# A change to a kernel

A Trainium2 kernel in Tile. Each change is traced through the code before it is run; then its result is given, and at the end why.

## The inputs

From the reference program:

~~~python
D_MODEL = 2048
BATCH = 1
SEQ = 256
DEPTH = 2
N_A = DEPTH // 2
N_B = DEPTH - N_A
POOL_WINDOWS = (2, 4, 8, 16)
N_POOL_GROUPS = len(POOL_WINDOWS)
POOL_GROUP = D_MODEL // N_POOL_GROUPS
N_DIFF_HEADS = D_MODEL // 256
DIFF_HEAD_DIM = D_MODEL // N_DIFF_HEADS // 2
V_HEAD_DIM = 2 * DIFF_HEAD_DIM
ROT_DIM = DIFF_HEAD_DIM // 4
ROPE_THETA = 500000.0
Q_BLOCK = 128
D_FF = -(-8 * D_MODEL // (3 * 256)) * 256
EPS = 1e-6
kernel_name = "yoco_pool_diffattn_hybrid"
_drawn_inputs = setup_inputs
def setup_inputs(seed: int = 0) -> dict:
    key = jax.random.key(seed)
    ks = jax.random.split(key, 20)
    f32 = jnp.float32
    D = D_MODEL
    def gain(k, shape):
        return 1.0 + 0.05 * jax.random.normal(k, shape, f32)
    return {
        "x": jax.random.normal(ks[0], (BATCH, SEQ, D), f32),
        "norm_mix_pre": gain(ks[1], (DEPTH, D)),
        "norm_mix_post": gain(ks[2], (DEPTH, D)),
        "norm_ffn_pre": gain(ks[3], (DEPTH, D)),
        "norm_ffn_post": gain(ks[4], (DEPTH, D)),
        "w_pool": jax.random.normal(ks[5], (N_A, N_POOL_GROUPS, POOL_GROUP, POOL_GROUP), f32) * POOL_GROUP ** -0.5,
        "pool_scale": 1.0 + 0.1 * jax.random.normal(ks[6], (N_A, D), f32),
        "kv_norm": gain(ks[7], (D,)),
        "w_kv": jax.random.normal(ks[8], (D, 2 * D), f32) * D ** -0.5,
        "w_q": jax.random.normal(ks[9], (N_B, D, D), f32) * D ** -0.5,
        "lambda_q1": 0.1 * jax.random.normal(ks[10], (N_B, DIFF_HEAD_DIM), f32),
        "lambda_k1": 0.1 * jax.random.normal(ks[11], (N_B, DIFF_HEAD_DIM), f32),
        "lambda_q2": 0.1 * jax.random.normal(ks[12], (N_B, DIFF_HEAD_DIM), f32),
        "lambda_k2": 0.1 * jax.random.normal(ks[13], (N_B, DIFF_HEAD_DIM), f32),
        "subln_gain": gain(ks[14], (N_B, V_HEAD_DIM)),
        "w_o": jax.random.normal(ks[15], (N_B, D, D), f32) * D ** -0.5,
        "w_ffn_gate": jax.random.normal(ks[16], (DEPTH, D, D_FF), f32) * D ** -0.5,
        "w_ffn_up": jax.random.normal(ks[17], (DEPTH, D, D_FF), f32) * D ** -0.5,
        "w_ffn_down": jax.random.normal(ks[18], (DEPTH, D_FF, D), f32) * D_FF ** -0.5,
    }
def setup_inputs(seed=0):
    import zlib
    import numpy as np
    out = dict(_drawn_inputs(seed))
    spreads = {}
    factors = {}
    for name, (base, spread) in spreads.items():
        noise = np.random.default_rng([zlib.crc32(name.encode()), seed]).standard_normal(out[name].shape)
        drawn = base * np.exp(spread * noise) if base else spread * noise
        out[name] = __import__('jax').numpy.asarray(drawn.astype(out[name].dtype))
    for name, factor in factors.items():
        out[name] = (out[name] * factor).astype(out[name].dtype)
    return out
~~~

## The kernel

This version passes the check below. Parts that the changes do not touch are left out, as marked.

~~~python
import math
from contextlib import ExitStack
import numpy as np
import concourse.bass as bass
import concourse.tile as tile
from concourse import mybir
from concourse.masks import make_identity
from concourse._compat import with_exitstack
F32 = mybir.dt.float32
F32R = mybir.dt.float32r
I32 = mybir.dt.int32
AF = mybir.ActivationFunctionType
ALU = mybir.AluOpType
AX = mybir.AxisListType
PSUM = bass.MemoryType.PSUM
P = 128
D = 2048
S = 256
NT = D // P
DFF = 5632
FT = DFF // P
NH = 8
HD = 128
VD = 256
ROT = 32
CB = 512
KC = 2
AHEAD = 3
RAWS = 11
LEAD = 8
QT = 4
SETS = 4
SLOTS = 68
def seven(i):
    return True
HASTE = 200
WINDOWS = (2, 4, 8, 16)
EPS = 1e-6
SPAN = 144
LAMBDA_INIT = 0.8 - 0.6 * math.exp(-0.3 * 1)
SCALE = HD ** -0.5
MASKED = -1e30
LAM = 5 * NT + 2
NCOL = LAM + 4
RSQRT_SEED = float(0x5F3759DF)
@with_exitstack
def yoco_kernel(ctx: ExitStack, tc: tile.TileContext, ins, out):
    nc = tc.nc
    const = ctx.enter_context(tc.tile_pool(name="const", bufs=1))
    hlp = ctx.enter_context(tc.tile_pool(name="hlp", bufs=SLOTS))
    wp = ctx.enter_context(tc.tile_pool(name="wp", bufs=3))
    tmp = ctx.enter_context(tc.tile_pool(name="tmp", bufs=2))
    tiny = ctx.enter_context(tc.tile_pool(name="tiny", bufs=2))
    dram = ctx.enter_context(tc.tile_pool(name="dram", bufs=1, space=bass.MemoryType.DRAM))
    psm = ctx.enter_context(tc.tile_pool(name="psm", bufs=6, space=PSUM))
    pss = ctx.enter_context(tc.tile_pool(name="pss", bufs=2, space=PSUM))
    count = [0]
    def uid(s):
        count[0] += 1
        return f"{s}_{count[0]}"
    def slot(dtype=F32):
        return hlp.tile([P, 512], dtype, tag="hl", name=uid("hl"))
    def bank():
        return psm.tile([P, 512], F32, tag="mm", name=uid("mm"))
    def side():
        return pss.tile([P, 512], F32, tag="ms", name=uid("ms"))
    def half(tag="h", bufs=4):
        return tmp.tile([P, 256], F32, tag=tag, name=uid(tag), bufs=bufs)
    def small(n, tag, dtype=F32, bufs=2):
        return tiny.tile([P, n], dtype, tag=tag, name=uid(tag), bufs=bufs)
    xrow = [[slot() for _ in range(4)] for _ in range(2)]
    x_in = ins["x"][0]
    for c in range(4):
        for tb in range(2):
            nc.sync.dma_start(xrow[tb][c], x_in[tb * P:(tb + 1) * P, c * CB:(c + 1) * CB])
    band = []
    for i in range(2):
        band.append(slot()[:, :2 * (SPAN + 16)].rearrange("p (g u) -> p g u", g=2))
        nc.sync.dma_start(band[i], ins["band"][:, 2 * i:2 * i + 2, :])
    cols = const.tile([P, NCOL], F32, name="cols")
    nc.gpsimd.dma_start(cols, ins["cols"])
    ident = const.tile([P, P], F32, name="ident")
    make_identity(nc, ident)
    ones = const.tile([P, P], F32, name="ones")
    nc.gpsimd.memset(ones, 1.0)
    eps = const.tile([P, 1], F32, name="eps")
    nc.vector.memset(eps, EPS)
    mask = const.tile([P, 2 * P], F32, name="mask")
# ... lines 89 to 95 left out
    def piece(w, r, c0):
        pieces.append(w[r:r + KC * P, c0:c0 + CB].rearrange("(kt p) n -> p kt n", p=P))
        return len(pieces) - 1
    def plan_block(w, rows, c0):
        for r in range(0, rows, KC * P):
            plan.append(("split", piece(w, r, c0)))
    def plan_plain(w0, c0, w1, c1):
        for r in range(0, D, KC * P):
            for w, c in ((w0, c0), (w1, c1)):
                plan.append(("split", piece(w, r, c)))
    def plan_seven(w, c0, c1):
# ... lines 107 to 109 left out
        def at(r0, c):
            return [piece(w, r0 + i * KC * P, c) for i in range(n)]
# ... lines 112 to 118 left out
        t1 = [("t1", key, i) for i in range(n)]
        early = [("sum", t1[i], b11[i], b12[i], True, False) for i in range(n)]
        early += [("sum", b12[i], b12[i], b22[i], False, False) for i in range(n)]
        place = len(plan)
        for i, e in enumerate(early):
            plan.insert(place - (len(early) - i) - 1, e) if place > 2 * len(early) else plan.append(e)
        t2 = [("sum", b11[i], t1[i], b22[i], False, False) for i in range(n)]
        t4 = [("sum", b21[i], b11[i], b21[i], False, True) for i in range(n)]
        body = []
        body += [("split", b11[i]) for i in range(n)]
# ... lines 129 to 142 left out
    LEFT = (FT - 4 * SETS) // KC
    ORDER = []
# ... lines 145 to 174 left out
    PAIRS = (DFF // CB - 1) // 2
    def plan_ffn(l):
        w_g, w_u = ins["w_ffn_gate"][l], ins["w_ffn_up"][l]
        plan_plain(w_g, 2 * PAIRS * CB, w_u, 2 * PAIRS * CB)
        for i in range(PAIRS):
            for n, w in enumerate((w_g, w_u)):
                if seven(2 * i + n):
                    plan_seven(w, 2 * i * CB, (2 * i + 1) * CB)
                else:
                    plan_plain(w, 2 * i * CB, w, (2 * i + 1) * CB)
        plan_down(ins["w_ffn_down"][l])
# ... lines 186 to 205 left out
    ready = []
# ... lines 207 to 209 left out
    def load_weights(upto):
        while loaded[0] < min(upto, len(by_turn)):
            i = by_turn[loaded[0]]
            raw = wp.tile([P, KC, CB], F32, tag="wr", name=uid("wr"), bufs=RAWS)
            nc.sync.dma_start(raw, pieces[i])
            raws[i] = raw
            loaded[0] += 1
    gate = [None, None]
    def behind(i, ins):
        if gate[i] is not None:
            tc.add_manual_dep(
                ins.ins, gate[i].ins.name,
                mybir.DependencyInfo(mybir.DependencyClass.NoSync, mybir.DependencyReason.DATA), reason="queue")
    def taken(i):
        uses[i] -= 1
        got = raws[i]
        if not uses[i]:
            del raws[i]
        return got
    def stage_weights(upto):
        while len(ready) < upto and staged[0] < len(plan):
            op = plan[staged[0]]
            staged[0] += 1
            for i in (op[1:2] if op[0] == "split" else op[2:4]):
                if isinstance(i, int):
                    load_weights(turns_of[i] + 1)
            if op[0] == "sum":
                _, to, a, b, new, by_dma = op
                if new:
                    raws[to] = wp.tile([P, KC, CB], F32, tag="wr", name=uid("wr"), bufs=RAWS)
                dst, x0, x1 = taken(to), taken(a), taken(b)
                if by_dma:
                    nc.gpsimd.dma_start(dst, x0 if b == to else x1, accum_op=ALU.add)
                else:
                    behind(1, nc.vector.tensor_tensor(out=dst, in0=x0, in1=x1, op=ALU.add))
            else:
                src = taken(op[1])
                wh = wp.tile([P, KC, CB], F32R, tag="wh", name=uid("wh"), bufs=AHEAD + 1)
                wl = wp.tile([P, KC, CB], F32R, tag="wl", name=uid("wl"), bufs=AHEAD + 1)
                behind(0, nc.scalar.copy(wh, src))
                behind(1, nc.vector.tensor_tensor(out=wl, in0=src, in1=wh.bitcast(F32), op=ALU.subtract))
                ready.append((wh, wl))
            load_weights(loaded_for(staged[0]))
    seen = [0]
    met = [0]
    def loaded_for(step):
        while met[0] < step:
            op = plan[met[0]]
            met[0] += 1
            for i in (op[1:2] if op[0] == "split" else op[2:4]):
                if isinstance(i, int):
                    seen[0] = max(seen[0], turns_of[i] + 1)
        return seen[0] + LEAD
    used = [0]
    def take_weights():
        i = used[0]
        used[0] += 1
        got = ready[i]
        ready[i] = None
        return got
    def next_weights():
        stage_weights(used[0] + 1 + AHEAD)
        return take_weights()
    later = []
    def nothing():
        pass
    def run_later(n=1):
        for _ in range(min(n, len(later))):
            later.pop(0)()
    def parts(xs, k, tb):
        if isinstance(xs[k], tuple):
            c = (k % 2) * S + tb * P
            return xs[k][0][:, c:c + P], xs[k][1][:, c:c + P]
        return xs[k][:, tb * P:(tb + 1) * P], xs[k][:, S + tb * P:S + (tb + 1) * P]
    def triple(ps, x, w, j, first, last):
        nc.tensor.matmul(ps, x[0], w[0][:, j, :], start=first, stop=False, skip_group_check=True)
        nc.tensor.matmul(ps, x[0], w[1][:, j, :], start=False, stop=False, skip_group_check=True)
        nc.tensor.matmul(ps, x[1], w[0][:, j, :], start=False, stop=last, skip_group_check=True)
    def group_plain(xs, feed=None, pace=lambda k0: 1, ahead=None):
        ps = [[bank() for _ in range(2)] for _ in range(2)]
        def product(tb, c, k0, w):
            for j in range(KC):
                k = k0 + j
                triple(ps[tb][c], parts(xs, k, tb), w, j, k == 0, k == NT - 1)
# ... lines 294 to 310 left out
        for k0 in range(k1, NT, KC):
            if feed is not None:
                feed(k0)
            for c in range(2):
                w = next_weights()
                for tb in range(2):
                    product(tb, c, k0, w)
                run_later(pace(k0))
        return [[lambda tb=tb, c=c: ps[tb][c] for c in range(2)] for tb in range(2)]
    def group_seven(xs, mix, pace=1):
        x, y = bank(), bank()
        z = v = None
        def product(ps, side_of, first, n=QT):
            for k0 in range(0, n, KC):
                w = next_weights()
                for j in range(KC):
                    triple(ps, side_of(k0 + j), w, j, first and k0 + j == 0, False)
                run_later(pace)
        def keep(ps):
            s = slot()
            with tc.high_priority(offset=HASTE):
                nc.scalar.copy(s, ps)
            return s
        def of(name):
            hi, lo = mix[name]
            return lambda k: (hi[:, k * P:(k + 1) * P], lo[:, k * P:(k + 1) * P])
        product(x, lambda k: parts(xs, k, 0), True)
        u1 = keep(x)
        product(y, lambda k: parts(xs, QT + k, 0), True)
        product(x, of("s2"), False)
        u2 = keep(x)
        z = bank()
        product(z, of("s1"), True)
        d = slot()
        with tc.high_priority(offset=HASTE):
            nc.vector.tensor_tensor(out=d, in0=z, in1=u2, op=ALU.subtract)
        product(x, of("s3"), False)
        u3 = keep(x)
        v = bank()
        product(v, of("s4"), True)
        product(x, lambda k: parts(xs, QT + k, 1), False)
        ps = [[y, v], [x, z]]
        for k0 in range(2 * QT, NT, KC):
            for c in range(2):
                w = next_weights()
                for tb in range(2):
                    for j in range(KC):
                        k = k0 + j
                        triple(ps[tb][c], parts(xs, k, tb), w, j, False, k == NT - 1)
                run_later(pace)
        def sum_of(ps, other, op):
            def get():
                s = slot()
                with tc.high_priority(offset=HASTE):
                    nc.vector.tensor_tensor(out=s, in0=ps, in1=other, op=op)
                return s
            return get
        return [
            [sum_of(y, u1, ALU.add), sum_of(v, d, ALU.add)],
            [lambda: x, sum_of(z, u3, ALU.subtract)],
        ]
    def block_r(xs, done, feed=None, tail=0, ps=None, k_from=0, pace=1):
        fresh = ps is None
        if fresh:
            ps = [bank() for _ in range(2)]
        end = len(xs) - 1
        def product(tb, k0, w):
            for j in range(KC):
                k = k0 + j
                triple(ps[tb], parts(xs, k, tb), w, j, fresh and k == 0, k == end)
        tail *= KC
        for k0 in range(k_from, len(xs) - tail, KC):
            if feed is not None:
                feed(k0)
            w = next_weights()
            for tb in range(2):
                product(tb, k0, w)
            run_later(pace)
        if tail:
            k1 = len(xs) - tail
            ws = []
            stage_weights(used[0] + AHEAD + 1)
            for k0 in range(k1, len(xs), KC):
                if feed is not None:
                    feed(k0)
                ws.append(take_weights())
                product(0, k0, ws[-1])
            done(0, ps[0])
            for i, w in enumerate(ws):
                product(1, k1 + i * KC, w)
                if i + 1 < len(ws):
                    stage_weights(used[0] + i + 1)
            done(1, ps[1])
        else:
            for tb in range(2):
                done(tb, ps[tb])
    def split(dst, src, gain):
        hi, lo = dst[:, :S], dst[:, S:]
        if gain is None:
            i0 = nc.scalar.copy(hi, src)
            i1 = nc.vector.tensor_tensor(out=lo, in0=src, in1=hi.bitcast(F32), op=ALU.subtract)
        else:
            i0 = nc.scalar.mul(hi, src, gain)
            i1 = nc.vector.scalar_tensor_tensor(
                out=lo, in0=src, scalar=gain, in1=hi.bitcast(F32), op0=ALU.mult, op1=ALU.subtract)
        return i0, i1
    def rsqrt(src, scale, base=None, first=False):
        n = src.shape[1]
        a = small(n, "rs_a")
        if base is None:
            nc.vector.tensor_scalar(out=a, in0=src, scalar1=scale, scalar2=EPS, op0=ALU.mult, op1=ALU.add)
        else:
            nc.vector.scalar_tensor_tensor(out=a, in0=src, scalar=scale, in1=base, op0=ALU.mult, op1=ALU.add)
        sd = small(n, "rs_sd")
        i0 = nc.scalar.activation(sd, src, AF.Sqrt, bias=eps if base is None else base, scale=scale)
        y = small(n, "rs_y")
        nc.vector.reciprocal(y, sd)
# ... lines 428 to 436 left out
    def gain_at(c0):
        return lambda k: cols[:, c0 + k:c0 + k + 1]
    mix_pre = [gain_at(0), gain_at(NT)]
    ffn_pre = [gain_at(2 * NT), gain_at(3 * NT)]
    kv_gain = gain_at(4 * NT)
    lam_p = small(2, "lam_p")
    for i in range(2):
        nc.vector.tensor_tensor(
            out=lam_p[:, i:i + 1], in0=cols[:, LAM + 2 * i:LAM + 2 * i + 1],
            in1=cols[:, LAM + 2 * i + 1:LAM + 2 * i + 2], op=ALU.mult)
    ps = side()
    nc.tensor.matmul(ps[:, 0:2], ones, lam_p, start=True, stop=True)
    lam_e = small(2, "lam_e")
    nc.scalar.activation(lam_e, ps[:, 0:2], AF.Exp)
    neg_lam = const.tile([P, 1], F32, name="neg_lam")
    nc.vector.tensor_tensor(out=neg_lam, in0=lam_e[:, 1:2], in1=lam_e[:, 0:1], op=ALU.subtract)
    nc.vector.tensor_scalar(out=neg_lam, in0=neg_lam, scalar1=-LAMBDA_INIT, scalar2=None, op0=ALU.add)
    nc.scalar.activation(small(2, "warm"), lam_e, AF.Sqrt)
    subln = const.tile([P, 2], F32, name="subln")
    nc.vector.tensor_scalar(out=subln, in0=cols[:, 5 * NT:5 * NT + 2], scalar1=1.0 - LAMBDA_INIT, scalar2=None, op0=ALU.mult)
    def on_rows(v):
        rows = [None] * 4
        def load(c):
            if rows[c] is None:
                rows[c] = slot()
            nc.sync.dma_start(rows[c], v[c * CB:(c + 1) * CB].partition_broadcast(P))
        return rows, [lambda c=c: load(c) for c in range(4)]
    def mean_rsqrt(ss, first=False):
        ms = small(1, "ms")
        nc.vector.tensor_reduce(out=ms, in_=ss, axis=AX.X, op=ALU.add)
        return rsqrt(ms, 1.0 / D, None, first)
    def square(src, total):
        nc.scalar.activation(slot(), src, AF.Square, accum_out=total)
    def sums():
        return [small(4, "ss", bufs=4) for _ in range(2)]
    ss = sums()
    for c in range(4):
        square(xrow[0][c], ss[0][:, c:c + 1])
        nc.vector.scalar_tensor_tensor(
            out=slot(), in0=xrow[1][c], scalar=1.0, in1=xrow[1][c], op0=ALU.mult, op1=ALU.mult,
            accum_out=ss[1][:, c:c + 1])
    r = [mean_rsqrt(ss[tb], True) for tb in range(2)]
    bs0, bs1 = [], []
    for i in range(2):
# ... lines 481 to 492 left out
    stage_weights(1)
    scale_rows, loads = on_rows(ins["pool_scale"][0])
    post_rows, more = on_rows(ins["norm_mix_post"][0])
    for i in range(4):
        scale_rows[i], post_rows[i] = slot(), slot()
    loads[0]()
    more[0]()
    xs = [slot(F32R) for _ in range(NT)]
    def windows(k):
        g = k // 4
        ps = side()
        sl = slice((k % 4) * P, (k % 4 + 1) * P)
        nc.tensor.matmul(
            ps[:, :SPAN], xrow[0][g][:, sl], bs0[g], start=True, stop=False, skip_group_check=True)
        nc.tensor.matmul(
            ps[:, P:S], xrow[1][g][:, sl], bs1[g], start=False, stop=True, skip_group_check=True)
        ins = split(xs[k], ps[:, :S], mix_pre[0](k))
        if k == 1:
            gate[:] = ins
    def add(m, r, tb, c, sl=slice(0, CB)):
        return nc.vector.scalar_tensor_tensor(
            out=xrow[tb][c][:, sl], in0=m[tb][c][:, sl], scalar=r[tb],
            in1=xrow[tb][c][:, sl], op0=ALU.mult, op1=ALU.add)
    def residual(m, r, rest, gain, keep=None, full=None):
        xs = [slot(F32R) for _ in range(NT)]
        done = [0]
        def ahead(tb):
            if tb:
                for sl in (slice(0, 256), slice(256, 512)):
                    add(m, r, 1, 0, sl)
            ps = side()
            at = slice(tb * P, (tb + 1) * P)
            for k in range(4):
                nc.tensor.transpose(
                    out=ps[:, k * P:(k + 1) * P], in_=xrow[tb][0][:, k * P:(k + 1) * P], identity=ident)
            for k in range(4):
                hi, lo = xs[k][:, at], xs[k][:, S + tb * P:S + (tb + 1) * P]
                src = ps[:, k * P:(k + 1) * P]
                i0 = nc.scalar.mul(hi, src, gain(k))
                i1 = nc.vector.scalar_tensor_tensor(
                    out=lo, in0=src, scalar=gain(k), in1=hi.bitcast(F32), op0=ALU.mult, op1=ALU.subtract)
                if k == 1:
                    gate[:] = [i0, i1]
            if keep is not None:
                for i in range(2):
                    nc.vector.tensor_copy(
                        keep[i].rearrange("p (j t) -> p j t", j=2)[:, :, at],
                        ps[:, i * S:(i + 1) * S].rearrange("p (j t) -> p j t", j=2))
            for i in range(2 if full is not None else 0):
                if not tb:
                    full.append(slot())
                for j in range(2):
                    nc.scalar.mul(
                        full[i][:, j * S + tb * P:j * S + (tb + 1) * P],
                        ps[:, (2 * i + j) * P:(2 * i + j + 1) * P], gain(2 * i + j))
            if tb:
                behind(1, add(m, r, 0, 1))
                add(m, r, 1, 1)
                done[0] = 2
        def turn(i):
            ps = side()
            for j in range(2):
                k = 2 * i + j
                for tb in range(2):
                    nc.tensor.transpose(
                        out=ps[:, j * S + tb * P:j * S + (tb + 1) * P],
                        in_=xrow[tb][k // 4][:, (k % 4) * P:(k % 4 + 1) * P], identity=ident)
            for j in range(2):
                ins = split(xs[2 * i + j], ps[:, j * S:(j + 1) * S], gain(2 * i + j))
            if i == 0:
                gate[:] = ins
            if keep is not None:
                nc.vector.tensor_copy(keep[i], ps)
            if full is not None and i < QT:
                full.append(slot())
                for j in range(2):
                    nc.scalar.mul(full[i][:, j * S:(j + 1) * S], ps[:, j * S:(j + 1) * S], gain(2 * i + j))
        def feed(k0):
            while done[0] < min(NT // 2, k0 // 2 + 2):
                i = done[0]
                if i == 0:
                    add(m, r, 1, 0, slice(0, 128))
                    add(m, r, 1, 0, slice(128, 256))
                elif i == 1:
                    add(m, r, 1, 0, slice(256, 512))
                if i in (1, 3, 5):
                    c = (i + 1) // 2
                    behind(1, add(m, r, 0, c))
                    add(m, r, 1, c)
                turn(i)
                if i in (1, 2, 3) and rest:
                    behind(1, rest.pop(0)())
                done[0] += 1
        ss2 = sums()
        r_col = []
        def squares(c):
            for tb in range(2):
                square(xrow[tb][c], ss2[tb][:, c:c + 1])
        later[:0] = [nothing, nothing] + [f for c in range(4) for f in (lambda c=c: squares(c), nothing)] + [
            lambda: r_col.extend(mean_rsqrt(ss2[tb]) for tb in range(2)),
        ]
        return xs, feed, r_col, ahead
    def project(blocks, gain_rows, scale_rows=None, feed=None, tail=2, ready=None, sets=None, pool=False):
        m = [[None] * 4 for _ in range(2)]
        ss = sums()
        r = [None, None]
        base = [None, None]
        rest = []
        def finish(c, tb, ps):
            m[tb][c] = slot()
            src = ps
            if scale_rows is not None:
                src = m[tb][c]
                nc.vector.tensor_tensor(out=src, in0=ps, in1=scale_rows[c], op=ALU.mult)
            square(src, ss[tb][:, c:c + 1])
            if c == 2:
                base[tb] = small(1, "base")
                nc.vector.tensor_reduce(out=base[tb], in_=ss[tb][:, :3], axis=AX.X, op=ALU.add)
                nc.vector.tensor_scalar(
                    out=base[tb], in0=base[tb], scalar1=1.0 / D, scalar2=EPS, op0=ALU.mult, op1=ALU.add)
                nc.scalar.activation(small(1, "warm"), base[tb], AF.Sqrt)
            if c == 3:
                r[tb] = rsqrt(ss[tb][:, 3:], 1.0 / D, base[tb], True)
                rest.append(lambda: nc.vector.tensor_tensor(out=m[tb][c], in0=src, in1=gain_rows[c], op=ALU.mult))
                if ready is not None:
                    ready(tb, m, r, rest)
                elif tb == 0:
                    add(m, r, 0, 0)
            else:
                nc.vector.tensor_tensor(out=m[tb][c], in0=src, in1=gain_rows[c], op=ALU.mult)
        if pool:
            for c in range(2):
                block_r(blocks[c], lambda tb, ps: finish(c, tb, ps), lambda k0: feed(c, k0))
            ps = [[bank() for _ in range(2)] for _ in range(2)]
            stage_weights(used[0] + AHEAD + 1)
            ws = []
            def product(tb, c, k0, w):
                xs = blocks[c]
                for j in range(KC):
                    k = k0 + j
                    triple(ps[tb][c - 2], parts(xs, k, tb), w, j, k == 0, k == len(xs) - 1)
            for tb in range(2):
                for c in (2, 3):
                    for k0 in range(0, len(blocks[c]), KC):
                        if tb == 0:
                            feed(c, k0)
                            ws.append(take_weights())
                            product(tb, c, k0, ws[-1])
                        else:
                            product(tb, c, k0, ws.pop(0))
                            if ws:
                                stage_weights(used[0] + 4 - len(ws))
                    finish(c, tb, ps[tb][c - 2])
            return m, r, rest
        if sets is None:
            for c in range(4):
                block_r(blocks[c], lambda tb, ps: finish(c, tb, ps), feed and (lambda k0: feed(c, k0)),
                        tail if c == 3 else 0)
            return m, r, rest
        hs, side_of, loads, midway = sets
        for c in (0, 2):
            loads[c]()
            banks = {}
            def at(name):
                fresh = name not in banks
                if fresh:
                    banks[name] = side() if name == "c" else bank()
                return banks[name], fresh
            home = {"b11": "a", "b21": "y", "t2": "b", "t1": "e", "t3": "c", "b22": "v", "t4": "w"}
            left = iter(range(4 * SETS, FT, KC))
            for step in ORDER:
                if step is None:
                    k0 = next(left)
                    feed(c, k0)
                    w = next_weights()
                    for tb in range(2):
                        for j in range(KC):
                            ps, fresh = at("yw"[tb])
                            triple(ps, parts(hs, k0 + j, tb), w, j, fresh, False)
                else:
                    i, name = step
                    xs = side_of(c, i, name)
                    w = next_weights()
                    for j in range(KC):
                        ps, fresh = at(home[name])
                        triple(ps, xs(j), w, j, fresh, False)
                run_later()
            def total(a, b, op):
                s = slot()
                with tc.high_priority(offset=HASTE):
                    nc.vector.tensor_tensor(out=s, in0=a, in1=b, op=op)
                return s
# ... lines 685 to 689 left out
            u3 = total(banks["c"], u2, ALU.add)
            u2 = None
            loads[c + 1]()
            finish(c, 0, total(banks["y"], u1, ALU.add))
            finish(c, 1, total(banks["w"], u3, ALU.add))
            u1 = None
            ps = [banks["v"], banks["e"]]
            banks.clear()
            if c:
                midway()
            def done(tb, ps):
                finish(c + 1, tb, total(ps, (d, u3)[tb], (ALU.add, ALU.subtract)[tb]))
            block_r(hs, done, lambda k0: feed(c + 1, k0), tail if c else 0, ps, 4 * SETS)
        return m, r, rest
    fed = [0]
    def feed_windows(g, k0):
        if k0 == 0 and g < 3:
            loads[g + 1]()
            more[g + 1]()
        while fed[0] < min(NT, 4 * g + k0 + 4):
            windows(fed[0])
            fed[0] += 1
    m, r, rest = project([xs[4 * g:4 * g + 4] for g in range(4)], post_rows, scale_rows, feed_windows, pool=True)
    def mixes(full):
        n = QT // 2
        made = {}
        def total(name, a, b, op):
            out = made[name] = slot()
            o3 = out.rearrange("p (k t) -> p k t", k=QT)
            for i in range(n):
                nc.vector.tensor_tensor(out=o3[:, 2 * i:2 * i + 2, :], in0=a(i), in1=b(i), op=op)
        def block(half, tb):
            return lambda i: full[half * n + i].rearrange("p (k t) -> p k t", k=2)[:, :, tb * P:(tb + 1) * P]
        def sum_at(name):
            return lambda i: made[name].rearrange("p (k t) -> p k t", k=QT)[:, 2 * i:2 * i + 2, :]
        mix = {}
        def cut(name):
            hi, lo = slot(F32R), slot(F32R)
            nc.scalar.copy(hi, made[name])
            nc.vector.tensor_tensor(out=lo, in0=made[name], in1=hi.bitcast(F32), op=ALU.subtract)
            mix[name] = (hi, lo)
        steps = [
            lambda: total("s1", block(0, 1), block(1, 1), ALU.subtract),
            lambda: total("s2", sum_at("s1"), block(0, 0), ALU.subtract),
            lambda: cut("s2"),
            lambda: total("s4", sum_at("s2"), block(1, 0), ALU.add),
            lambda: cut("s1"),
            lambda: total("s3", block(0, 0), block(0, 1), ALU.subtract),
            lambda: cut("s4"),
            lambda: cut("s3"),
        ]
        return mix, steps
    def put_away():
        rest_at = dram.tile([S, D], F32, tag="rest", name=uid("rest"), bufs=2)
        for tb in range(2):
            for c in range(4):
                nc.gpsimd.dma_start(rest_at[tb * P:(tb + 1) * P, c * CB:(c + 1) * CB], xrow[tb][c])
                xrow[tb][c] = None
        def back():
            for c in range(4):
                for tb in range(2):
                    xrow[tb][c] = slot()
                    nc.gpsimd.dma_start(xrow[tb][c], rest_at[tb * P:(tb + 1) * P, c * CB:(c + 1) * CB])
        return back
    def hidden(xs, feed, r_col, full, ahead):
        ht = [None] * FT
        last = 2 * PAIRS
        back = []
        def turn_block(b, h):
            for i in range(2):
                def turn(i=i):
                    ps = side()
                    for j in range(2):
                        k = 2 * i + j
                        for tb in range(2):
                            nc.tensor.transpose(
                                out=ps[:, j * S + tb * P:j * S + (tb + 1) * P],
                                in_=h[tb][:, k * P:(k + 1) * P], identity=ident)
                    t = ht[4 * b + 2 * i] = slot()
                    nc.scalar.copy(t, ps)
                later.append(turn)
        def gated(src, tb):
            g = slot()
            nc.scalar.activation(g, src, AF.Silu, scale=r_col[tb])
            return g
        def times(src, g, tb):
            h = slot()
            nc.vector.scalar_tensor_tensor(
                out=h, in0=src, scalar=r_col[tb], in1=g, op0=ALU.mult, op1=ALU.mult)
            return h
        mix, steps = mixes(full)
        later.extend(steps)
        hs = [None] * FT
        mixed = [{} for _ in range(SETS)]
        def cut(hi, lo, src):
            nc.scalar.copy(hi, src)
            nc.vector.tensor_tensor(out=lo, in0=src, in1=hi.bitcast(F32), op=ALU.subtract)
        def ht_at(k):
            while ht[k] is None:
                run_later()
            return ht[k]
        def split_hidden(k):
            if hs[k] is None:
                hi, lo = slot(F32R), slot(F32R)
                cut(hi, lo, ht_at(k))
                hs[k] = hs[k + 1] = (hi, lo)
                if k >= 4 * SETS:
                    ht[k] = None
# ... lines 798 to 813 left out
        def set_sums(i):
# ... lines 815 to 819 left out
            def half_of(t, n):
                return t[:, n * S:(n + 1) * S].rearrange("p (k t) -> p k t", k=2)
# ... lines 822 to 829 left out
            cut(hi23, lo23, g)
            hi, lo = made.pop("s1")
            cut(hi[:, S:], lo[:, S:], f[:, :S])
            cut(both[:, :S], both[:, S:], f[:, S:])
            def half_pair(hi, lo, a, b):
                return lambda j: (hi[:, a + j * P:a + (j + 1) * P], lo[:, b + j * P:b + (j + 1) * P])
            made["t2"] = half_pair(hi23, lo23, 0, 0)
            made["t3"] = half_pair(hi23, lo23, S, S)
            made["b22"] = half_pair(both, both, 0, S)
        def side_of(c, i, name):
            if not c:
                if name == "b11":
                    set_blocks(i)
                elif name == "b21":
                    set_sums(i)
                elif name == "t3" and i + 1 < SETS:
                    set_blocks(i + 1)
            got = mixed[i][name]
            if c and name == "t4":
                mixed[i].clear()
            return got
        def feed_hidden(c, k0):
            if not c:
                for k in range(k0, min(FT, k0 + 2 * KC), 2):
                    split_hidden(k)
        def ahead_of_down():
            set_blocks(0)
            split_hidden(4 * SETS)
        out = group_plain(xs, feed, lambda k0: 2 if k0 >= NT // 2 else 1, ahead)
        while not r_col:
            run_later()
        g = [gated(out[tb][0](), tb) for tb in range(2)]
        h = [times(out[tb][1](), g[tb], tb) for tb in range(2)]
        later.append(lambda: back.append(put_away()))
        turn_block(last, h)
        for i in range(PAIRS):
            g = None
            for n in range(2):
                if i == PAIRS - 1 and n == 1:
                    later.extend([nothing] * 16 + [ahead_of_down])
                if seven(2 * i + n):
                    while len(mix) < 4:
                        run_later()
                    out = group_seven(xs, mix)
                else:
                    out = group_plain(xs)
                if n == 0:
                    g = [[None, None], [None, None]]
                    for c in range(2):
                        for tb in range(2):
                            g[tb][c] = gated(out[tb][c](), tb)
                else:
                    for c in range(2):
                        h = [times(out[tb][c](), g[tb][c], tb) for tb in range(2)]
                        turn_block(2 * i + c, h)
        while not back:
            run_later()
        return hs, side_of, feed_hidden, back[0]
    full = []
    xs, feed, r_col, ahead = residual(m, r, rest, ffn_pre[0], full=full)
    hs, side_of, feed_hidden, back = hidden(xs, feed, r_col, full, ahead)
    xs = full = None
    post_rows, loads = on_rows(ins["norm_ffn_post"][0])
    m, r, rest = project(None, post_rows, feed=feed_hidden, sets=(hs, side_of, loads, back))
    xt = [slot() for _ in range(NT // 2)]
    xs, feed, r_col, ahead = residual(m, r, rest, kv_gain, xt)
    xq = [slot(F32R) for _ in range(NT)]
    full_q = []
    def part_of(k):
        return xt[k // 2][:, (k % 2) * S:(k % 2 + 1) * S]
    def fill(i):
        full_q.append(slot())
        for j in range(2):
            nc.scalar.mul(full_q[i][:, j * S:(j + 1) * S], part_of(2 * i + j), mix_pre[1](2 * i + j))
    rope = slot()[:, :4 * ROT].rearrange("p (b a d) -> p b a d", b=2, a=2)
    nc.scalar.dma_start(rope, ins["rope"].rearrange("(b p) a d -> p b a d", p=P))
    def rotated(src, tb):
        row = slot()
        nc.scalar.mul(row, src, r_col[tb])
        top = row.rearrange("p (h d) -> p h d", h=CB // HD)[:, :, :ROT]
        sw = half()[:, :CB // HD * ROT].rearrange("p (h d) -> p h d", h=CB // HD)
        n = ROT // 2
        for to, at in ((slice(0, n), slice(n, ROT)), (slice(n, ROT), slice(0, n))):
            nc.vector.tensor_tensor(
                out=sw[:, :, to], in0=top[:, :, at],
                in1=rope[:, tb, 1, to].unsqueeze(1).to_broadcast([P, CB // HD, n]), op=ALU.mult)
        nc.vector.tensor_tensor(
            out=top, in0=top, in1=rope[:, tb, 0, :].unsqueeze(1).to_broadcast([P, CB // HD, ROT]), op=ALU.mult)
        nc.vector.tensor_tensor(out=top, in0=top, in1=sw, op=ALU.add)
        return row
    def head_of(row, i):
        ps = side()
        for j in range(2):
            for tb in range(2):
                nc.tensor.transpose(
                    out=ps[:, j * S + tb * P:j * S + (tb + 1) * P],
                    in_=row[tb][:, (2 * i + j) * P:(2 * i + j + 1) * P], identity=ident)
        pair = slot()
        nc.scalar.copy(pair, ps)
        return pair
    keys = [None] * NH
    back = []
    def key(h, row, i):
        keys[h] = head_of(row, i)
    mix_q, steps = mixes(full_q)
    for c in range(2):
        if c == 0:
            got = group_plain(xs, feed, lambda k0: 2 if k0 >= NT // 2 else 1, ahead)
            while not r_col:
                run_later()
        else:
            got = group_plain(xs, None, lambda k0: 2)
        for b in range(2):
            row = [rotated(got[tb][b](), tb) for tb in range(2)]
            for i in range(2):
                later.append(lambda h=4 * c + 2 * b + i, row=row, i=i: key(h, row, i))
        if c == 0:
            later.append(lambda: back.append(put_away()))
            for k in range(NT):
                later.append(lambda k=k: split(xq[k], part_of(k), mix_pre[1](k)))
                if k < NT // 2 and k % 2:
                    later.append(lambda i=k // 2: fill(i))
            later.extend(steps)
    attn = [None] * NH
    def softmax(h, q):
        k = keys[h]
        at = []
        for qb in range(2):
            nk = (qb + 1) * P
            sc_ps = side()
            for j in range(2):
                nc.tensor.matmul(
                    sc_ps[:, j * nk:(j + 1) * nk], q[:, j * S + qb * P:j * S + (qb + 1) * P],
                    k[:, j * S:j * S + nk], start=True, stop=True)
            sc = slot()
            sc3 = sc[:, :2 * nk].rearrange("p (j k) -> p j k", j=2)
            nc.vector.scalar_tensor_tensor(
                out=sc3, in0=sc_ps[:, :2 * nk].rearrange("p (j k) -> p j k", j=2), scalar=SCALE,
                in1=mask[:, 2 * P - nk:].unsqueeze(1).to_broadcast([P, 2, nk]), op0=ALU.mult, op1=ALU.add)
            top = small(2, "sm_max")
            nc.vector.tensor_reduce(out=top, in_=sc3, axis=AX.X, op=ALU.max, negate=True)
            tot = small(2, "sm_sum")
            for j in range(2):
                nc.scalar.activation(
                    sc3[:, j, :], sc3[:, j, :], AF.Exp, bias=top[:, j:j + 1], accum_out=tot[:, j:j + 1])
            rec = small(2, "sm_rec")
            nc.vector.reciprocal(rec, tot)
            nc.vector.tensor_tensor(out=rec[:, 1:2], in0=rec[:, 1:2], in1=neg_lam, op=ALU.mult)
            a = half()
            nc.vector.tensor_scalar(
                out=a[:, :nk], in0=sc3[:, 0, :], scalar1=rec[:, 0:1], scalar2=None, op0=ALU.mult)
            nc.vector.scalar_tensor_tensor(
                out=a[:, :nk], in0=sc3[:, 1, :], scalar=rec[:, 1:2], in1=a[:, :nk], op0=ALU.mult, op1=ALU.add)
            at.append(a)
        attn[h] = at
    a_t = [None] * NH
    def turn(h):
        at = attn[h]
        ps = side()
        for i, (qb, kb) in enumerate(((0, 0), (1, 0), (1, 1))):
            nc.tensor.transpose(
                out=ps[:, i * P:(i + 1) * P], in_=at[qb][:, kb * P:(kb + 1) * P], identity=ident)
        a_t[h] = slot()
        nc.scalar.copy(a_t[h][:, :3 * P], ps[:, :3 * P])
    for c in range(2):
        while len(mix_q) < 4 or None in keys[:4 * c]:
            run_later()
        got = group_seven(xq, mix_q)
        for b in range(2):
            row = [rotated(got[tb][b](), tb) for tb in range(2)]
            for i in range(2):
                q = []
                h = 4 * c + 2 * b + i
                later.extend([
                    lambda q=q, row=row, i=i: q.append(head_of(row, i)), nothing,
                    lambda q=q, h=h: softmax(h, q.pop()), nothing,
                    lambda h=h: turn(h),
                ])
    xo = [slot(F32R) for _ in range(NT)]
    o_row = [None] * NH
    def values(h, v):
        hc = slice((h % 2) * VD, (h % 2 + 1) * VD)
        a = a_t[h]
        ps = side()
        nc.tensor.matmul(ps[:, :VD], a[:, 0:P], v[0][:, hc], start=True, stop=True)
        nc.tensor.matmul(ps[:, VD:], a[:, P:2 * P], v[0][:, hc], start=True, stop=False)
        nc.tensor.matmul(ps[:, VD:], a[:, 2 * P:3 * P], v[1][:, hc], start=False, stop=True)
        so = small(2, "o_ss")
        for qb in range(2):
            j = half()
            nc.scalar.activation(j, ps[:, qb * VD:(qb + 1) * VD], AF.Square, accum_out=so[:, qb:qb + 1])
        r = rsqrt(so, 1.0 / VD)
        o = o_row[h] = slot()
        for qb in range(2):
            nc.scalar.mul(o[:, qb * VD:(qb + 1) * VD], ps[:, qb * VD:(qb + 1) * VD], r[:, qb:qb + 1])
    def outputs(h):
        o = o_row[h]
        ps = side()
        for vb in range(2):
            for qb in range(2):
                nc.tensor.transpose(
                    out=ps[:, vb * S + qb * P:vb * S + (qb + 1) * P],
                    in_=o[:, qb * VD + vb * P:qb * VD + (vb + 1) * P], identity=ident)
        for vb in range(2):
            split(xo[2 * h + vb], ps[:, vb * S:(vb + 1) * S], subln[:, vb:vb + 1])
    post_rows, loads = on_rows(ins["norm_mix_post"][1])
    later.extend(loads)
    for b in range(4):
        v = [slot() for _ in range(2)]
        block_r(xs, lambda tb, ps: nc.scalar.mul(v[tb], ps, r_col[tb]), pace=2 if b else 1)
        hs = [2 * b, 2 * b + 1]
        vals = [lambda h=h, v=v: values(h, v) for h in hs]
        outs = [lambda h=h: outputs(h) for h in hs]
        steps = [vals[0], nothing, vals[1], outs[0], nothing, outs[1]]
        if b < 2:
            later[:0] = steps
        else:
            later.extend(steps)
    back[0]()
    m, r, rest = project([xo] * 4, post_rows, tail=4)
    full = []
    xs, feed, r_col, ahead = residual(m, r, rest, ffn_pre[1], full=full)
    hs, side_of, feed_hidden, back = hidden(xs, feed, r_col, full, ahead)
    xs = full = None
    def store(tb, m, r, rest):
        for c in range(4):
            if c == 3:
                rest.pop()()
            add(m, r, tb, c)
            nc.sync.dma_start(out[0, tb * P:(tb + 1) * P, c * CB:(c + 1) * CB], xrow[tb][c])
    post_rows, loads = on_rows(ins["norm_ffn_post"][1])
    project(None, post_rows, feed=feed_hidden, tail=AHEAD + 1, ready=store, sets=(hs, side_of, loads, back))
_ROWS = ["norm_mix_post", "norm_ffn_post", "pool_scale"]
_COLS = [
    "norm_mix_pre", "norm_ffn_pre", "kv_norm", "subln_gain", "lambda_q1", "lambda_k1", "lambda_q2", "lambda_k2",
]
_WEIGHTS = ["w_pool", "w_kv", "w_q", "w_o", "w_ffn_gate", "w_ffn_up", "w_ffn_down"]
# ... lines 1067 to 1088 left out
def kernel(**inputs):
    import concourse.bacc as bacc
    from concourse.bass_utils import run_bass_kernel_spmd
    nc = bacc.Bacc("TRN2", target_bir_lowering=False, num_devices=1, dynamic_dma_scratch_size=2048)
    arrays, aps = {}, {}
    given = {n: inputs[n] for n in ["x"] + _ROWS + _WEIGHTS}
    given["cols"] = np.concatenate([np.asarray(inputs[n]).reshape(-1, P) for n in _COLS]).T
    for name, a in {**given, **_tables()}.items():
        a = np.ascontiguousarray(a)
        arrays[f"in_{name}"] = a
        aps[name] = nc.dram_tensor(f"in_{name}", a.shape, mybir.dt.from_np(a.dtype), kind="ExternalInput").ap()
    out = nc.dram_tensor("out_0", (1, S, D), F32, kind="ExternalOutput").ap()
# ... lines 1101 to 1105 left out
~~~

## The check

Each version is built for the chip and then run in the instruction-level simulator with its race detector on. The run must end, and the outputs must be finite and agree with the reference within bounds. A version can fail by a data race, a semaphore race, a deadlock, NaN or inf, wrong values, a read of memory that it has not written, or a refusal by the build. The simulator fills memory that was never written with NaN and refuses most reads of bytes that still belong to an earlier tile. Tile gives a tile its slot at its first write; tiles of one tag take their slots in the order in which the code first writes them, while other ready work may be reordered; a deadlock over slots is found when the kernel is built.

## Change 1, to the kernel above

~~~diff
--- before.py
+++ after.py
@@ -72,7 +72,7 @@
     x_in = ins["x"][0]
     for c in range(4):
         for tb in range(2):
-            nc.sync.dma_start(xrow[tb][c], x_in[tb * P:(tb + 1) * P, c * CB:(c + 1) * CB])
+            (nc.sync, nc.scalar)[tb].dma_start(xrow[tb][c], x_in[tb * P:(tb + 1) * P, c * CB:(c + 1) * CB])
     band = []
     for i in range(2):
         band.append(slot()[:, :2 * (SPAN + 16)].rearrange("p (g u) -> p g u", g=2))
@@ -369,7 +369,7 @@
             [sum_of(y, u1, ALU.add), sum_of(v, d, ALU.add)],
             [lambda: x, sum_of(z, u3, ALU.subtract)],
         ]
-    def block_r(xs, done, feed=None, tail=0, ps=None, k_from=0, pace=1):
+    def block_r(xs, done, feed=None, tail=0, ps=None, k_from=0, pace=1, hold=None):
         fresh = ps is None
         if fresh:
             ps = [bank() for _ in range(2)]
@@ -400,7 +400,10 @@
                 product(1, k1 + i * KC, w)
                 if i + 1 < len(ws):
                     stage_weights(used[0] + i + 1)
-            done(1, ps[1])
+            if hold is None:
+                done(1, ps[1])
+            else:
+                hold.append(lambda: done(1, ps[1]))
         else:
             for tb in range(2):
                 done(tb, ps[tb])
@@ -451,6 +454,9 @@
     neg_lam = const.tile([P, 1], F32, name="neg_lam")
     nc.vector.tensor_tensor(out=neg_lam, in0=lam_e[:, 1:2], in1=lam_e[:, 0:1], op=ALU.subtract)
     nc.vector.tensor_scalar(out=neg_lam, in0=neg_lam, scalar1=-LAMBDA_INIT, scalar2=None, op0=ALU.add)
+    idle = side()
+    for _ in range(18):
+        nc.tensor.matmul(idle[:, :P], ones, ident, start=True, stop=True)
     nc.scalar.activation(small(2, "warm"), lam_e, AF.Sqrt)
     subln = const.tile([P, 2], F32, name="subln")
     nc.vector.tensor_scalar(out=subln, in0=cols[:, 5 * NT:5 * NT + 2], scalar1=1.0 - LAMBDA_INIT, scalar2=None, op0=ALU.mult)
@@ -513,7 +519,7 @@
         return nc.vector.scalar_tensor_tensor(
             out=xrow[tb][c][:, sl], in0=m[tb][c][:, sl], scalar=r[tb],
             in1=xrow[tb][c][:, sl], op0=ALU.mult, op1=ALU.add)
-    def residual(m, r, rest, gain, keep=None, full=None):
+    def residual(m, r, rest, gain, hold, keep=None, full=None):
         xs = [slot(F32R) for _ in range(NT)]
         done = [0]
         def ahead(tb):
@@ -549,6 +555,9 @@
                 behind(1, add(m, r, 0, 1))
                 add(m, r, 1, 1)
                 done[0] = 2
+            else:
+                for f in hold:
+                    f()
         def turn(i):
             ps = side()
             for j in range(2):
@@ -592,7 +601,7 @@
             lambda: r_col.extend(mean_rsqrt(ss2[tb]) for tb in range(2)),
         ]
         return xs, feed, r_col, ahead
-    def project(blocks, gain_rows, scale_rows=None, feed=None, tail=2, ready=None, sets=None, pool=False):
+    def project(blocks, gain_rows, scale_rows=None, feed=None, tail=2, ready=None, sets=None, pool=False, hold=None):
         m = [[None] * 4 for _ in range(2)]
         ss = sums()
         r = [None, None]
@@ -642,12 +651,15 @@
                             product(tb, c, k0, ws.pop(0))
                             if ws:
                                 stage_weights(used[0] + 4 - len(ws))
-                    finish(c, tb, ps[tb][c - 2])
+                    if tb == 0:
+                        finish(c, tb, ps[tb][c - 2])
+                    else:
+                        hold.append(lambda c=c: finish(c, 1, ps[1][c - 2]))
             return m, r, rest
         if sets is None:
             for c in range(4):
                 block_r(blocks[c], lambda tb, ps: finish(c, tb, ps), feed and (lambda k0: feed(c, k0)),
-                        tail if c == 3 else 0)
+                        tail if c == 3 else 0, hold=hold)
             return m, r, rest
         hs, side_of, loads, midway = sets
         for c in (0, 2):
@@ -699,7 +711,7 @@
                 midway()
             def done(tb, ps):
                 finish(c + 1, tb, total(ps, (d, u3)[tb], (ALU.add, ALU.subtract)[tb]))
-            block_r(hs, done, lambda k0: feed(c + 1, k0), tail if c else 0, ps, 4 * SETS)
+            block_r(hs, done, lambda k0: feed(c + 1, k0), tail if c else 0, ps, 4 * SETS, hold=hold)
         return m, r, rest
     fed = [0]
     def feed_windows(g, k0):
@@ -709,7 +721,8 @@
         while fed[0] < min(NT, 4 * g + k0 + 4):
             windows(fed[0])
             fed[0] += 1
-    m, r, rest = project([xs[4 * g:4 * g + 4] for g in range(4)], post_rows, scale_rows, feed_windows, pool=True)
+    hold = []
+    m, r, rest = project([xs[4 * g:4 * g + 4] for g in range(4)], post_rows, scale_rows, feed_windows, pool=True, hold=hold)
     def mixes(full):
         n = QT // 2
         made = {}
@@ -886,13 +899,15 @@
             run_later()
         return hs, side_of, feed_hidden, back[0]
     full = []
-    xs, feed, r_col, ahead = residual(m, r, rest, ffn_pre[0], full=full)
+    xs, feed, r_col, ahead = residual(m, r, rest, ffn_pre[0], hold, full=full)
     hs, side_of, feed_hidden, back = hidden(xs, feed, r_col, full, ahead)
     xs = full = None
     post_rows, loads = on_rows(ins["norm_ffn_post"][0])
-    m, r, rest = project(None, post_rows, feed=feed_hidden, sets=(hs, side_of, loads, back))
+    hold = []
+    m, r, rest = project(
+        None, post_rows, feed=feed_hidden, tail=4, sets=(hs, side_of, loads, back), hold=hold)
     xt = [slot() for _ in range(NT // 2)]
-    xs, feed, r_col, ahead = residual(m, r, rest, kv_gain, xt)
+    xs, feed, r_col, ahead = residual(m, r, rest, kv_gain, hold, xt)
     xq = [slot(F32R) for _ in range(NT)]
     full_q = []
     def part_of(k):
@@ -995,16 +1010,17 @@
         while len(mix_q) < 4 or None in keys[:4 * c]:
             run_later()
         got = group_seven(xq, mix_q)
+        to_q, to_a, to_t = [], [], []
         for b in range(2):
             row = [rotated(got[tb][b](), tb) for tb in range(2)]
             for i in range(2):
                 q = []
                 h = 4 * c + 2 * b + i
-                later.extend([
-                    lambda q=q, row=row, i=i: q.append(head_of(row, i)), nothing,
-                    lambda q=q, h=h: softmax(h, q.pop()), nothing,
-                    lambda h=h: turn(h),
-                ])
+                to_q.append(lambda q=q, row=row, i=i: q.append(head_of(row, i)))
+                to_a.append(lambda q=q, h=h: softmax(h, q.pop()))
+                to_t.append(lambda h=h: turn(h))
+        for i in range(4):
+            later.extend([to_q[i], nothing, to_a[i], nothing, to_t[i]])
     xo = [slot(F32R) for _ in range(NT)]
     o_row = [None] * NH
     def values(h, v):
@@ -1046,9 +1062,10 @@
         else:
             later.extend(steps)
     back[0]()
-    m, r, rest = project([xo] * 4, post_rows, tail=4)
+    hold = []
+    m, r, rest = project([xo] * 4, post_rows, tail=4, hold=hold)
     full = []
-    xs, feed, r_col, ahead = residual(m, r, rest, ffn_pre[1], full=full)
+    xs, feed, r_col, ahead = residual(m, r, rest, ffn_pre[1], hold, full=full)
     hs, side_of, feed_hidden, back = hidden(xs, feed, r_col, full, ahead)
     xs = full = None
     def store(tb, m, r, rest):
~~~

### Trace

1. The hunks in order.
   - x loads: `xrow[1][c]` loads move from `nc.sync` to `nc.scalar`. Tag `hl`.
   - `block_r`: new `hold`; the tail path's `done(1, ps[1])` may be deferred.
   - `idle`: one `ms` PSUM tile, 18 matmuls of `ones` and `ident` into 128 columns.
   - `residual`: new positional `hold`, run at the end of `ahead(0)`.
   - `project`: takes `hold`. The pool branch defers `finish(2, 1, ..)` and `finish(3, 1, ..)`; the other two branches pass it to `block_r`.
   - Call sites: three `project`/`residual` pairs get a fresh list; the first down projection gets `tail=4`.
   - Attention: three lists of closures, extended after the `b` loop.

2. The x loads. Does the second queue disturb slots or order? Each DMA still writes its own `slot()`, in code order c=0 tb=0, c=0 tb=1, and so on. A plain HBM-to-SBUF copy is legal from the Activation queue. The readers (`square`, the `scalar_tensor_tensor` with `accum_out`, the window matmuls) name the same tiles, so their waits are drawn from the new DMA.

3. `idle`. Operands: `ones` is F32 [128,128] from `memset`, `ident` F32 [128,128] from `make_identity`; both are written earlier in the code. The output is 128 fp32 columns, 512 bytes of one 2 KiB bank. All 18 have `start=True`, so none adds to stale contents. All write from TensorE, and the Trainium skill's PSUM page states that MATMULs complete in program order, so the rewrites of one region are ordered. Does the unread tile keep one of the two `ms` slots? It has accessors, and its release depends on those 18 matmuls alone. The earlier `ms` tile is freed by the Exp. `windows` can then take both in turn.

4. Late binding in the deferred calls. In `block_r`, `hold.append(lambda: done(1, ps[1]))` closes over that call's own `done` and `ps`. For `[xo] * 4`, `done` is `lambda tb, ps: finish(c, tb, ps)` with `c` read late. Only c=3 has a tail, and the loop ends at c=3, so the late read gives 3.
   In the sets branch `done` reads `c`, `d` and `u3` late. Only c=2 has a tail, then the loop ends; `c + 1` is 3, and (d, u3)[1] is the u3 of the second pass. The printed lines set only `u1` and `u2` to None, and `banks.clear()` empties the dict while `ps` keeps `v` and `e`. In the pool branch `c=c` is bound and `ps` is not reassigned before the return.

5. Are the deferred results there before their readers? For the pool, the hold list is [c=2, c=3]. In `finish`, c=2 makes `base[1]`, and c=3 makes `r[1]` from it and appends the tb=1 gain product to `rest`. `ahead(0)` reads `xrow[0][0]`, which `finish(3, 0)` updated by `add(m, r, 0, 0)`; nothing of tb=1 is read. The held calls follow. `ahead(1)` begins with `add(m, r, 1, 0, sl)`, reading `m[1][0]` (complete) and `r[1]` (now set in the same list).
   `ahead(1)` sets `done[0] = 2`, so `feed` pops `rest` at i=2 and i=3: tb=0's product, then tb=1's. The column-3 adds come at i=5, after both. The lines of `group_plain` that call `ahead` are left out; the printed `ahead` depends on 0 before 1, as its `if tb:` branches show, for instance `full.append` under `not tb`.

6. Is any list run twice or never? `residual` gets each of the three lists once; `hold = []` precedes each `project`. The last `project` passes no hold, and `block_r` then calls `done(1, ps[1])` directly, so the output store still happens for tb=1. Every `residual` call supplies `hold` in position; `xt` still lands in `keep`, and `full` is by name.

7. PSUM banks, tag `mm`, 6 slots. At the pool's end four banks are used: two for tb=0, released by `finish`, and two held for tb=1. `group_plain` creates four tiles, but a slot is taken at first write. With two held, four are free, so even writing all four before the hold cannot block. At the down projection only `e` is held (`v` goes with `done(0)`), leaving five. At the output projection two are taken: one held for tb=1, and tb=0's, which the product in `rest` still reads.
   Could the closures left in `hold` keep banks alive? `out` in `hidden` still names one group's x, y, z, v while the next `group_seven` writes four more, 8 names for 6 slots; release must follow the accessors, as Tile is described to do. The kept closures therefore cost nothing.

8. SBUF slots, tag `hl`, 68. New ordering: `xs[0..3]` and two `full` or `xt` tiles are first written before the tiles that the held calls write (`m[1][2]` and `m[1][3]` among them for the pool). The fullest spot is the first down projection: 14 pairs of `hs` at k≥16 give 28, `xrow` 8, `m` 8, `post_rows` 4, `d` and `u3` 2, which is 50. Adding 6 early tiles, a `total` and a square scratch gives 58, even if no `hs` tile were freed. The output projection has 16 `xo` in place of 28 `hs`. No cycle over slots arises.

9. `tail=4`. `tail *= KC` gives 8; `len(xs)` is 44, so k1=36 and k0 runs 36, 38, 40, 42: four weight pairs. `stage_weights(used[0] + 4)` leaves exactly four staged and tags `wh` and `wl` have AHEAD + 1 = 4 slots. In the tb=1 loop, i=0 asks for used+1, whose `wh` waits for `ws[0]`'s last matmul, already traced; i=1 and i=2 likewise. Those matmuls wait on nothing in the held finish. For their slots the early `wh` copies on ScalarE wait on those matmuls, so no ring forms there.

10. Tiny tiles. `ss[1]` is first written at c=0 before the hold; `ss2` is first written by `squares` later, four slots for four tiles. `base` has two slots for two tiles. The `rsqrt` calls keep the order tb=0, tb=1, then `mean_rsqrt`; the tiny tiles of its left-out lines see no new order.

11. Attention. Between the `b` passes nothing runs `later`; the four rounds of `[to_q, nothing, to_a, nothing, to_t]` reproduce the former order, with `q`, `row`, `i` and `h` bound as defaults. Each `softmax` still pops what its own `head_of` appended.

12. Weighing. No place shows a missing writer, a cycle or an illegal operand. The riskiest new access is `add(m, r, 1, 0, sl)` in `ahead(1)`, which reads an `r[1]` made by a deferred `finish`; `for f in hold: f()` at the end of `ahead(0)` closes it. What remains uncertain is the unprinted part of `group_plain`. The forecast is a pass.

Verdict before the run: it passes the check (chance of passing: 88 in 100).

### Result

The version passed the check.

## Why change 1 passed

A near version deadlocked:

~~~text
DeadlockException: Deadlock detected!
Tile h_2099_8694 (needed by I-8695, InstActivation from kernel.py::1038) is waiting for a slot of tag 'h' of pool 'tmp' (bufs=4); all of that tag's slots are held by h_2055_8528, h_2061_8544, h_2078_8621, h_2084_8637.
Tile wh_2308_9473 (needed by I-9475, InstTensorCopy from kernel.py::249) is waiting for a slot of tag 'wh' of pool 'wp' (bufs=4); all of that tag's slots are held by wh_2273_9355, wh_2276_9373, wh_2279_9391, wh_2294_9431.
[cut]
~~~

From that version to this one:

~~~diff
--- before.py
+++ after.py
@@ -655,5 +655,5 @@
                         finish(c, tb, ps[tb][c - 2])
                     else:
-                        finish(c, 1, ps[1][c - 2])
+                        hold.append(lambda c=c: finish(c, 1, ps[1][c - 2]))
             return m, r, rest
         if sets is None:
@@ -1020,8 +1020,6 @@
                 to_a.append(lambda q=q, h=h: softmax(h, q.pop()))
                 to_t.append(lambda h=h: turn(h))
-        later.extend([
-            to_q[0], to_q[1], nothing, to_a[0], to_q[2], nothing, to_a[1], to_q[3], nothing, to_a[2],
-            to_t[0], nothing, to_a[3], to_t[1], nothing, to_t[2], nothing, nothing, to_t[3],
-        ])
+        for i in range(4):
+            later.extend([to_q[i], nothing, to_a[i], nothing, to_t[i]])
     xo = [slot(F32R) for _ in range(NT)]
     o_row = [None] * NH
~~~

The easiest place to break is the `h` tag, with `bufs=4`. Each `softmax` leaves two `half()` tiles in `attn[h]`, and they stay occupied until `turn(h)` transposes them. `values` also needs `half()` tiles for its Square scratch, and `later[:0] = steps` can put it ahead of queued turns.

`later.extend([to_q[i], nothing, to_a[i], nothing, to_t[i]])` places each turn before the next softmax. At most one head is then pending, two of four slots, so `values` always finds one.

The near version queued `to_a[0]` and `to_a[1]`, and even `to_a[2]`, before `to_t[0]`. Its message names an InstActivation as the waiter, which for tag `h` can only be the Square in `values`. The four holders fall in pairs six ids apart (2055 and 2061, 2078 and 2084), matching the six names that one `softmax` pass creates: two heads not yet turned. Their turns come later in code order, and the tag's slots go out in code order. The link by which those turns could not run first is likely the two `ms` slots or the engine order; the message is cut. The stuck `wh` tile is likely a consequence. The deferred pool `finish` lines play no part.

On a chip. No chip run of this version is shown, and a pass in the simulator leaves that open.

The trace in hindsight. The forecast was right. Step 11 reached the deciding lines and rightly found the former order kept, which holds the pending heads at one. It checked the order and the bindings but never counted the four `h` slots, so the nearest real risk was closed only by the sameness of the order. Steps 5 and 7 to 10 checked the deferred `finish` calls, banks, slots and weights. The result settles those doubts for this build. Steps 4, 5 and 10 leaned on left-out lines: the making of `d`, the `ahead` calls in `group_plain`, and part of `rsqrt`.

To carry over. When closures that make and release tiles of one tag are reordered or interleaved, count how many tiles are pending at each point where other queued work, such as steps pushed to the front of the list, needs a slot of that tag before the releasing step.
